# A change to a kernel

A Trainium2 kernel in Tile. Each change is traced through the code before it is run; then its result is given, and at the end why.

## The inputs

From the reference program:

~~~python
D_MODEL = 1024
BATCH = 1
SEQ = 1024
DEPTH = 2
GRID_W = 64
BLOCK_Q = 128
CHUNK = 128
ROPE_THETA = 10000.0
EPS = 1e-6
A_HEADS = 8
A_KV_HEADS = 2
A_HEAD_DIM = 64
A_WIDTH = A_HEADS * A_HEAD_DIM
A_KV_WIDTH = A_KV_HEADS * A_HEAD_DIM
B_GROUPS = 4
B_GROUP_DIM = 128
B_WIDTH = B_GROUPS * B_GROUP_DIM
M_HEADS = 4
M_HEAD_DIM = 128
M_WIDTH = M_HEADS * M_HEAD_DIM
MEM_LEN = 256
N_BRANCH = 3
BRANCH_WIDTH = 512
IN_SPLITS = (A_WIDTH, A_KV_WIDTH, A_KV_WIDTH, A_WIDTH,
             B_WIDTH, B_WIDTH, B_WIDTH,
             M_WIDTH, M_WIDTH,
             N_BRANCH * D_MODEL)
IN_WIDTH = sum(IN_SPLITS)
kernel_name = "hybrid_gqa_gmlp_memory_encoder"
_first_inputs = setup_inputs
_narrow_inputs = setup_inputs
~~~

The reference program's inputs, by name, type and shape:

~~~text
x: float32 [1, 1024, 1024]
mem: float32 [1, 256, 1024]
norm_g: float32 [2, 1024]
w_in: float32 [2, 1024, 6912]
q_norm_g: float32 [2, 64]
k_norm_g: float32 [2, 64]
sg_ln_g: float32 [2, 512]
sg_ln_b: float32 [2, 512]
w_s: float32 [2, 4, 128, 128]
b_s: float32 [2, 4, 128]
mem_norm_g: float32 [2, 1024]
w_mem_kv: float32 [2, 1024, 1024]
w_br: float32 [2, 3, 512, 1024]
w_out: float32 [2, 1024, 1024]
final_g: float32 [1024]
~~~

## The kernel

This version passes the check below.

~~~python
from contextlib import ExitStack
import concourse.bass as bass
import concourse.tile as tile
from concourse import mybir
from concourse.masks import make_identity
from concourse._compat import with_exitstack
F32 = mybir.dt.float32
F32R = mybir.dt.float32r
AF = mybir.ActivationFunctionType
ALU = mybir.AluOpType
AX = mybir.AxisListType
PSUM = bass.MemoryType.PSUM
P = 128
T = 1024
D = 1024
NT = T // P
KT = D // P
DEPTH = 2
EPS = 1e-6
GRID_W = 64
MEM = 256
NB = 3
IN_W = 6912
Q0, K0, V0, ZA0, UB0, VB0, ZB0, QM0, ZM0, G0 = 0, 512, 640, 768, 1280, 1792, 2304, 2816, 3328, 3840
MOVING = {1: "b11", 2: "b21", 3: "b22", 4: "t4", 5: "t1", 6: "t2", 7: "t3"}
PLACE = {1: -1, 6: 1, 2: 2, 7: 4, 5: 5, 4: 7, 3: 10}
EARLY = 4
AHEAD = 7
LEAD = 3
@with_exitstack
def trunk(ctx, tc, x_in, mem, norm_g, w_in, q_norm_g, k_norm_g, sg_ln_g, sg_ln_b, w_s, b_s,
          mem_norm_g, w_mem_kv, w_br, w_out, final_g, rope_t, out):
    nc = tc.nc
    const = ctx.enter_context(tc.tile_pool(name="const", bufs=1))
    slp = ctx.enter_context(tc.tile_pool(name="slp", bufs=15))
    wp = ctx.enter_context(tc.tile_pool(name="wp", bufs=8))
    rawp = ctx.enter_context(tc.tile_pool(name="rawp", bufs=2))
    b2p = ctx.enter_context(tc.tile_pool(name="b2p", bufs=18))
    sm = ctx.enter_context(tc.tile_pool(name="sm", bufs=4))
    dram = ctx.enter_context(tc.tile_pool(name="dram", bufs=1, space=bass.MemoryType.DRAM))
    ps_t = ctx.enter_context(tc.tile_pool(name="ps_t", bufs=2, space=PSUM))
    ps_m = ctx.enter_context(tc.tile_pool(name="ps_m", bufs=1, space=PSUM))
    def slab(shape=(P, 4, 512), dt=F32R):
        return slp.tile(list(shape), dt, name="s8", tag="s8")
    def wt(shape=(P, 4, 256), dt=F32R):
        return wp.tile(list(shape), dt, name="wt", tag="wt")
    def b2(dt=F32, shape=(P, 512)):
        return b2p.tile(list(shape), dt, name="b2", tag="b2")
    wide = [None]
    def psS(dt=F32):
        return wide[0].tile([P, 1024], dt, name="psS", tag="psS")
    def psB(dt=F32):
        return wide[0].tile([P, 512], dt, name="psB", tag="psB")
    scope = [ctx.enter_context(ExitStack())]
    def banks(n):
        scope[0].close()
        wide[0] = scope[0].enter_context(tc.tile_pool(name="ps%d" % n, bufs=n, space=PSUM, reuse_waits="tile"))
    def psT(dt=F32):
        return ps_t.tile([P, 512], dt, name="psT", tag="psT")
    def psM(dt=F32):
        return ps_m.tile([P, 512], dt, name="psM", tag="psM")
    def psA(dt=F32):
        return ps_m.tile([P, 512], dt, name="psA", tag="psA")
    def f32(ap):
        return ap.bitcast(F32)
    def pe(op):
        tc.stamp_issue_order_token(op.ins, "pe")
    def dma(out, in_):
        nc.sync.dma_start(out=out, in_=in_)
    eye = b2()[:, :P]
    make_identity(nc, eye)
    identr = const.tile([P, P], F32R, name="identr")
    nc.vector.tensor_copy(identr, eye)
    ident = f32(identr)
    mhalf = const.tile([P, 8], F32, name="mhalf")
    nc.vector.memset(mhalf, -0.5)
    def dt_(name, shape):
        return dram.tile(list(shape), F32, name=name)
    x_mid = dt_("x_mid", (T, D))
    def mm3(ps, sh, sl, mh, ml, start, stop, skip=False):
        pe(nc.tensor.matmul(ps, sh, mh, start=start, stop=False, skip_group_check=skip))
        pe(nc.tensor.matmul(ps, sh, ml, start=False, stop=False, skip_group_check=skip))
        pe(nc.tensor.matmul(ps, sl, mh, start=False, stop=stop, skip_group_check=skip))
    def turn(out, in_, idn=None):
        pe(nc.tensor.transpose(out, in_, ident if idn is None else idn))
    def split(h, l, src, scale=None, lo=None):
        lo = lo or nc.vector
        if scale is None:
            nc.scalar.copy(h, src)
            lo.tensor_tensor(out=l, in0=src, in1=f32(h), op=ALU.subtract)
        else:
            nc.scalar.activation(h, src, AF.Copy, scale=scale)
            return nc.vector.scalar_tensor_tensor(out=l, in0=src, scalar=scale, in1=f32(h),
                                                  op0=ALU.mult, op1=ALU.subtract)
    def rstd_of(ss, n, width):
        r = sm.tile([P, n], F32, name="rstd", tag="rstd%d" % n)
        with tc.high_priority(offset=300):
            nc.gpsimd.tensor_scalar(out=r, in0=ss, scalar1=1.0 / width, scalar2=EPS, op0=ALU.mult, op1=ALU.add)
            nc.gpsimd.tensor_tensor(out=r, in0=r, in1=mhalf[:, :n], op=ALU.pow)
        return r
    def rms_rows(x, gb, out=None):
        dump = wt((P, D), F32)
        ss = sm.tile([P, 1], F32, name="ss", tag="ss1")
        nc.scalar.activation(dump, x, AF.Square, accum_out=ss)
        r = rstd_of(ss, 1, D)
        nc.vector.scalar_tensor_tensor(out=x if out is None else out, in0=x, scalar=r, in1=gb, op0=ALU.mult, op1=ALU.mult)
    def fetch(src, c0, ncol, nk=KT, k0=0):
        raw = rawp.tile([P, nk, ncol], F32, name="raw", tag="raw")
        dma(raw, src[k0 * P:(k0 + nk) * P, c0:c0 + ncol].rearrange("(k p) n -> p k n", p=P))
        return raw
    def split_w(raw, lo=None):
        w = wt([P, 2] + [int(n) for n in raw.shape[1:]])
        tc.stamp_issue_order_token(nc.scalar.copy(w[:, 0], raw).ins, "cast")
        (lo or nc.gpsimd).tensor_tensor(out=w[:, 1], in0=raw, in1=f32(w[:, 0]), op=ALU.subtract)
        return w[:, 0], w[:, 1]
    kv_d = [dt_("kv_d%d" % l, (4, P, 4, MEM)) for l in range(DEPTH)]
    raw_kv = []
    wanted = [(l, n) for l in range(DEPTH) for n in range(4)]
    def get_kv():
        if wanted:
            l, n = wanted.pop(0)
            raw_kv.append(fetch(w_mem_kv[l], n * 256, 256))
    def memory(l):
        gb = wt((P, D), F32)
        rows = slab((P, 2, D), F32)
        dma(rows[:, 0], mem[0, :P])
        dma(gb, mem_norm_g[l].partition_broadcast(P))
        dma(rows[:, 1], mem[0, P:2 * P])
        yield
        for mt in range(2):
            rms_rows(rows[:, mt], gb)
        mTh, mTl = slab((P, KT, MEM)), slab((P, KT, MEM))
        for mt in range(2):
            for i in range(2):
                pt = psT()
                for j in range(4):
                    turn(pt[:, j * P:(j + 1) * P], rows[:, mt, (4 * i + j) * P:(4 * i + j + 1) * P])
                m = slice(mt * P, (mt + 1) * P)
                k = slice(4 * i, 4 * i + 4)
                split(mTh[:, k, m], mTl[:, k, m], pt.rearrange("p (k t) -> p k t", k=4))
        yield
        for n in range(4):
            raw = raw_kv.pop(0)
            get_kv()
            W = [split_w(raw[:, i:i + 2], nc.vector if i % 4 else nc.gpsimd) for i in range(0, KT, 2)]
            for j in range(2):
                ps = psB()[:, :256]
                c = slice(j * P, (j + 1) * P)
                for kt in range(KT):
                    wh, wl = W[kt // 2]
                    if n < 2:
                        mm3(ps, wh[:, kt % 2, c], wl[:, kt % 2, c], mTh[:, kt], mTl[:, kt], kt == 0, kt == KT - 1)
                    else:
                        mm3(ps, mTh[:, kt, c], mTl[:, kt, c], wh[:, kt % 2], wl[:, kt % 2], kt == 0, kt == KT - 1)
                s = b2(F32R, (P, 2, 256))
                split(s[:, 0], s[:, 1], ps)
                if n < 2:
                    dma(kv_d[l][2 * n + j, :, :2].rearrange("p a m -> p a m"), f32(s))
                else:
                    for h in range(2):
                        dma(kv_d[l][2 * (n - 2) + h, :, 2:, c], f32(s[:, :, h * P:(h + 1) * P]))
            yield
    class Tokens:
        def __init__(self):
            self.ops = {}
            self.later = []
        def get(self, name):
            if name not in self.ops:
                self.ops[name] = slab(), slab()
            return self.ops[name]
        def rest(self):
            return [z[2] for z in sorted(self.later, key=lambda z: (("t3", "t1", "t4").index(z[0]), z[1]))]
        def put(self, y, tt):
            c = slice((tt % 4) * P, (tt % 4 + 1) * P)
            pts = []
            for i in range(2):
                pt = (psM, psA)[i]() if tt % 2 else psT()
                for j in range(4):
                    turn(pt[:, j * P:(j + 1) * P], y[:, (4 * i + j) * P:(4 * i + j + 1) * P])
                pts.append(pt.rearrange("p (k t) -> p k t", k=4))
            if tt < 4:
                for i, name in enumerate(("b11", "b21")):
                    h, l = self.get(name)
                    split(h[:, :, c], l[:, :, c], pts[i])
                return
            four = (P, 4, P)
            tensor = nc.vector.tensor_tensor
            b12 = b2(F32, four)
            nc.scalar.copy(b12, pts[0])
            h, l = self.get("b22")
            split(h[:, :, c], l[:, :, c], pts[1])
            t1, t2, t3, t4 = (b2(F32, four) for _ in range(4))
            b11, b21 = (tuple(f32(z)[:, :, c] for z in self.get(n)) for n in ("b11", "b21"))
            tensor(out=t3, in0=pts[1], in1=b12, op=ALU.subtract)
            tensor(out=t1, in0=b12, in1=b11[0], op=ALU.subtract)
            tensor(out=t1, in0=t1, in1=b11[1], op=ALU.subtract)
            tensor(out=t2, in0=pts[1], in1=t1, op=ALU.subtract)
            h, l = self.get("t2")
            split(h[:, :, c], l[:, :, c], t2, lo=nc.gpsimd if tt < NT - 1 else nc.vector)
            tensor(out=t4, in0=b21[0], in1=t2, op=ALU.subtract)
            tensor(out=t4, in0=t4, in1=b21[1], op=ALU.add)
            def part(name, t):
                def step():
                    h, l = self.get(name)
                    split(h[:, :, c], l[:, :, c], t, lo=nc.gpsimd if tt % 2 else nc.vector)
                self.later.append((name, tt, step))
            for name, t in (("t3", t3), ("t1", t1), ("t4", t4)):
                part(name, t)
    def combos(quad):
        a11, a12, a21, a22 = (quad(j, k) for j in range(2) for k in range(2))
        tensor = nc.vector.tensor_tensor
        def part():
            return b2(F32, (P, 4, P))
        def rest():
            s1, s2 = part(), part()
            tensor(out=s1, in0=a21, in1=a22, op=ALU.add)
            tensor(out=s2, in0=s1, in1=a11, op=ALU.subtract)
            yield 6, split_w(s2)
            s3 = part()
            tensor(out=s3, in0=a11, in1=a21, op=ALU.subtract)
            yield 7, split_w(s3)
            s4 = part()
            tensor(out=s4, in0=a12, in1=s2, op=ALU.subtract)
            yield 5, split_w(s1)
            yield 4, split_w(a22)
            yield 3, split_w(s4)
        return a11, a12, rest()
    zbank = [0]
    class Block:
        def __init__(self, use):
            self.use = use
        def product(self, p, w, h):
            def mm(ps, start):
                for k in range(4):
                    mm3(ps, w[0][:, k], w[1][:, k], h[0][:, k], h[1][:, k], start and k == 0, k == 3, skip=True)
            def add(ps, t, o):
                with tc.high_priority(offset=400):
                    nc.vector.tensor_tensor(out=o, in0=ps, in1=t, op=ALU.add)
            if p == 1:
                self.X = psB()
                mm(self.X, True)
                self.c1 = b2()
                with tc.high_priority(offset=400):
                    nc.scalar.copy(self.c1, self.X)
            elif p == 6:
                self.Y = psB()
                mm(self.Y, True)
                self.u2 = b2()
                add(self.Y, self.c1, self.u2)
            elif p == 2:
                mm(self.X, False)
                self.use(0, 0, self.X, True)
            elif p == 7:
                mm(self.Y, False)
                self.u3 = b2()
                add(self.Y, self.c1, self.u3)
            elif p == 5:
                zbank[0] = 1 - zbank[0]
                self.Z = psM() if zbank[0] else psA()
                mm(self.Z, True)
                add(self.Z, self.u3, self.u3)
                self.use(1, 1, self.u3, False)
            elif p == 4:
                mm(self.Y, False)
                add(self.Y, self.c1, self.c1)
                self.use(1, 0, self.c1, False)
            else:
                mm(self.Z, False)
                add(self.Z, self.u2, self.u2)
                self.use(0, 1, self.u2, False)
    def half(th):
        return slice(th * 512, (th + 1) * 512)
    class Layer:
        def __init__(self, l):
            def d(name, *shape):
                return dt_(f"{name}{l}", shape)
            self.l = l
            self.proj = d("proj_d", 10, P, T)
            self.uz = d("uz_d", 4, P, T)
            self.za = d("za_d", 4, P, T)
            self.zm = d("zm_d", 4, P, T)
            self.qm = d("qm_d", 4, P, 2, T)
            self.g = d("g_d", 3 * KT, P, T)
            self.yb = d("yb_d", 4, P, 2, T)
            self.k = d("k_d", 2, P, 2, T)
            self.v = d("v_d", P, 2, NT, P)
            self.qs = d("qs_d", 2, NT, P, 512)
    def blocks(L):
        def silu2(z):
            t = b2()
            nc.scalar.activation(t, z, AF.Tanh, scale=0.5)
            nc.vector.scalar_tensor_tensor(out=t, in0=t, scalar=1.0, in1=z, op0=ALU.add, op1=ALU.mult)
            return t
        def keep(dst):
            def use(j, th, z, bank):
                if bank:
                    t = b2()
                    nc.scalar.copy(t, z)
                    z = t
                dma(dst[j][:, half(th)], z)
            return use
        def gate(dst):
            def use(j, th, z, bank):
                dma(dst[j][:, half(th)], silu2(z))
            return use
        def both(dst):
            got = {}
            def use(j, th, z, bank):
                got[j, th] = z
                if (0, th) in got and (1, th) in got:
                    a = silu2(got[1, th])
                    u = got[0, th]
                    (nc.gpsimd if th else nc.vector).tensor_tensor(out=a, in0=a, in1=u, op=ALU.mult)
                    dma(dst[:, half(th)], a)
            return use
        def parts(dst):
            def use(j, th, z, bank):
                h, lo = b2(F32R), b2(F32R)
                split(h, lo, z, lo=nc.vector if bank else nc.gpsimd)
                dma(dst[j][:, 0, half(th)], f32(h))
                dma(dst[j][:, 1, half(th)], f32(lo))
            return use
        def logit(dst):
            def use(j, th, z, bank):
                t = b2() if bank else z
                nc.scalar.activation(t, z, AF.Tanh, scale=0.5)
                dma(dst[j][:, half(th)], t)
            return use
        out = [(K0, V0, keep(L.proj[4:6]))]
        out += [(Q0 + i * 256, Q0 + i * 256 + P, keep(L.proj[2 * i:2 * i + 2])) for i in range(2)]
        out += [(UB0 + f * P, ZB0 + f * P, both(L.uz[f])) for f in range(4)]
        out += [(VB0 + i * 256, VB0 + i * 256 + P, keep(L.proj[6 + 2 * i:8 + 2 * i])) for i in range(2)]
        out += [(ZA0 + i * 256, ZA0 + i * 256 + P, gate(L.za[2 * i:2 * i + 2])) for i in range(2)]
        out += [(QM0 + i * 256, QM0 + i * 256 + P, parts(L.qm[2 * i:2 * i + 2])) for i in range(2)]
        out += [(ZM0 + i * 256, ZM0 + i * 256 + P, gate(L.zm[2 * i:2 * i + 2])) for i in range(2)]
        out += [(G0 + i * 256, G0 + i * 256 + P, logit(L.g[2 * i:2 * i + 2])) for i in range(12)]
        return out
    def in_proj(L, H, between, side, closing):
        todo = blocks(L)
        n = len(todo)
        seq = [(b + j, p) for b in range(0, EARLY, 2) for p in (1, 2) for j in range(2)]
        seq += [(b + j, p) for b in range(0, EARLY, 2) for p in (6, 7, 5, 4, 3) for j in range(2)]
        seq += sorted(((b, p) for b in range(EARLY, n) for p in PLACE), key=lambda z: 7 * z[0] + PLACE[z[1]])
        state = [Block(use) for _, _, use in todo]
        src = w_in[L.l]
        loads = [(todo[b][0], todo[b + 1][0]) for b in range(0, EARLY, 2)] + [z[:2] for z in todo]
        raws, rests, ops = [], {}, {}
        def get_raw():
            if loads:
                cols = loads.pop(0)
                raw = rawp.tile([P, KT, 2, P], F32, name="raw", tag="raw")
                if cols[1] == cols[0] + P:
                    dma(raw.rearrange("p k j n -> p k (j n)"), src[:, cols[0]:cols[0] + 2 * P].rearrange("(k p) n -> p k n", p=P))
                else:
                    for j, c in enumerate(cols):
                        dma(raw[:, :, j], src[:, c:c + P].rearrange("(k p) n -> p k n", p=P))
                raws.append(raw)
        def quad(raw):
            return lambda j, k: raw[:, 4 * k:4 * k + 4, j]
        def operand(b, p):
            if b < EARLY and p < 3:
                o = split_w(quad(raws[0])(b % 2, p - 1), nc.vector if p == 2 else nc.gpsimd)
                if b % 2 and p == 2:
                    raws.pop(0)
                    get_raw()
                return o
            if b not in rests:
                rests[b] = combos(quad(raws.pop(0)))
            if p < 3:
                return split_w(rests[b][p - 1])
            q, o = next(rests[b][2])
            assert q == p
            if p == 4:
                get_raw()
            return o
        get_raw()
        get_raw()
        made = 0
        running = []
        for i, (b, p) in enumerate(seq):
            while made < min(i + 1 + AHEAD, len(seq)):
                ops[seq[made]] = operand(*seq[made])
                made += 1
            state[b].product(p, ops.pop((b, p)), H.get(MOVING[p]))
            between(i)
            while side and side[0][0] <= i:
                running.append([i, side.pop(0)[1]])
            if i == len(seq) - 8:
                closing()
            for r in [r for r in running if r[0] <= i][:2]:
                m = next(r[1], None)
                if m is None:
                    running.remove(r)
                else:
                    r[0] = i + m
        assert not running and not side
    class Rope:
        def __init__(self, v, tab, nh, tt, out, sq):
            self.v, self.nh, self.out, self.sq = v, nh, out, sq
            self.cos, self.sin = tab[:, 0, tt], tab[:, 1, tt]
        def heads(self, t):
            return t.rearrange("p (h d) -> p h d", h=self.nh)
        def begin(self):
            nc.scalar.activation(self.sq, self.v, AF.Square)
            nc.vector.tensor_tensor(out=self.heads(self.out), in0=self.heads(self.v),
                                    in1=self.cos.unsqueeze(1).broadcast_to([P, self.nh, 64]), op=ALU.mult)
        def turn(self):
            nh = self.nh
            ss = sm.tile([P, nh], F32, name="ssq", tag="ssq%d" % nh)
            nc.vector.tensor_reduce(out=ss, in_=self.heads(self.sq), axis=AX.X, op=ALU.add)
            self.r = rstd_of(ss, nh, 64)
            v5 = self.v.rearrange("p (h a s f) -> p h a s f", h=nh, a=2, s=2)
            o5 = self.sq.rearrange("p (h a s f) -> p h a s f", h=nh, a=2, s=2)
            s5 = self.sin.rearrange("p (a s f) -> p a s f", a=2, s=2)
            for s in range(2):
                nc.vector.tensor_tensor(out=o5[:, :, :, s], in0=v5[:, :, :, 1 - s],
                                        in1=s5[:, :, s].unsqueeze(1).broadcast_to([P, nh, 2, 16]), op=ALU.mult)
            nc.vector.tensor_tensor(out=self.out, in0=self.out, in1=self.sq, op=ALU.add)
        def end(self):
            t3 = self.heads(self.out)
            nc.vector.tensor_tensor(out=t3, in0=t3, in1=self.r.unsqueeze(2).broadcast_to([P, self.nh, 64]), op=ALU.mult)
            return t3
    def rope_table(tab, gb, cs, scale):
        nc.vector.scalar_tensor_tensor(out=tab[:, 0], in0=cs[:, 0], scalar=scale, in1=gb.unsqueeze(1).broadcast_to([P, NT, 64]),
                                       op0=ALU.mult, op1=ALU.mult)
        g5 = gb.rearrange("p (a s f) -> p a s f", a=2, s=2)
        c5 = cs[:, 1].rearrange("p t (a s f) -> p t a s f", a=2, s=2)
        o5 = tab[:, 1].rearrange("p t (a s f) -> p t a s f", a=2, s=2)
        for a in range(2):
            for s in range(2):
                nc.vector.scalar_tensor_tensor(out=o5[:, :, a, s], in0=c5[:, :, a, s], scalar=scale,
                                               in1=g5[:, a, 1 - s].unsqueeze(1).broadcast_to([P, NT, 16]), op0=ALU.mult, op1=ALU.mult)
    tabs = [None]
    def tables(l):
        cs = wt((P, 2, NT, 64), F32)
        dma(cs, rope_t)
        t = b2()
        gains = [t[:, i * 64:(i + 1) * 64] for i in range(2)]
        dma(gains[0], k_norm_g[l].partition_broadcast(P))
        dma(gains[1], q_norm_g[l].partition_broadcast(P))
        yield 2
        tab = slab((P, 2, 2, NT, 64), F32)
        rope_table(tab[:, 0], gains[0], cs, 1.0)
        rope_table(tab[:, 1], gains[1], cs, 0.125)
        tabs[0] = tab[:, 0], tab[:, 1]
    def qkv(L, tt):
        t = slice(tt * P, (tt + 1) * P)
        qt, kt = b2(F32, (P, 4, P)), b2(F32, (P, 2, P))
        dma(qt, L.proj[0:4, :, t].rearrange("f p t -> p f t"))
        dma(kt, L.proj[4:6, :, t].rearrange("f p t -> p f t"))
        yield 4
        pt = psT()
        for f in range(2):
            turn(pt[:, f * P:(f + 1) * P], kt[:, f])
        kr = b2()
        nc.scalar.copy(kr[:, :256], pt[:, :256])
        pt = psT()
        for f in range(4):
            turn(pt[:, f * P:(f + 1) * P], qt[:, f])
        qr = b2()
        nc.scalar.copy(qr, pt)
        yield 1
        v = kr[:, P:2 * P].rearrange("p (g d) -> p g d", g=2)
        vs = b2(F32R, (P, 2, 2, 64))
        nc.scalar.copy(vs[:, :, 0], v)
        tabk, tabq = tabs[0]
        tmp = b2()
        k = Rope(kr[:, :P], tabk, 2, tt, tmp[:, :P], tmp[:, P:2 * P])
        q = Rope(qr, tabq, 8, tt, b2(), b2())
        k.begin()
        q.begin()
        yield 1
        nc.vector.tensor_tensor(out=vs[:, :, 1], in0=v, in1=f32(vs[:, :, 0]), op=ALU.subtract)
        dma(L.v[:, :, tt], f32(vs).rearrange("p g s d -> p g (s d)"))
        q.turn()
        k.turn()
        yield 1
        q, k = q.end(), k.end()
        yield 1
        ks = b2(F32R, (P, 2, 2, 2, 64))
        for s in range(2):
            nc.scalar.copy(ks[:, :, 0, s], k)
        qs = [b2(F32R, (P, 4, 2, 64)) for _ in range(2)]
        for g in range(2):
            nc.scalar.copy(qs[g][:, :, 0], q[:, 4 * g:4 * g + 4])
        yield 1
        for s in range(2):
            nc.vector.tensor_tensor(out=ks[:, :, 1, s], in0=k, in1=f32(ks[:, :, 0, s]), op=ALU.subtract)
        for g in range(2):
            nc.vector.tensor_tensor(out=qs[g][:, :, 1], in0=q[:, 4 * g:4 * g + 4], in1=f32(qs[g][:, :, 0]), op=ALU.subtract)
        yield 1
        pt = psT(F32R)
        for g in range(2):
            for i in range(2):
                turn(pt[:, (2 * g + i) * P:(2 * g + i + 1) * P], ks[:, g, i].rearrange("p s d -> p (s d)"), identr)
        o = b2(F32R)
        nc.scalar.copy(o, f32(pt))
        for g in range(2):
            dma(L.k[g, :, :, t], f32(o[:, g * 256:(g + 1) * 256]).rearrange("p (i t) -> p i t", i=2))
        yield 1
        for g in range(2):
            pt = psT(F32R)
            for h in range(4):
                turn(pt[:, h * P:(h + 1) * P], qs[g][:, h].rearrange("p s d -> p (s d)"), identr)
            o = b2(F32R)
            nc.scalar.copy(o, f32(pt))
            dma(L.qs[g, tt], f32(o))
    spat = [None]
    def spatial_consts(l):
        c = slab((P, 2048), F32)
        gbb = c[:, :1024].rearrange("p (i n) -> p i n", i=2)
        dma(gbb[:, 0], sg_ln_g[l].partition_broadcast(P))
        dma(gbb[:, 1], sg_ln_b[l].partition_broadcast(P))
        w = b2(F32, (P, 4, P))
        dma(w, w_s[l].rearrange("g p q -> p g q"))
        bs = b2(F32, (P, 4, P))
        dma(bs, b_s[l].partition_broadcast(P))
        yield 2
        pt = psT()
        for g in range(4):
            turn(pt[:, g * P:(g + 1) * P], w[:, g])
        wsT = wt((P, 4, 2, P))
        split(wsT[:, :, 0], wsT[:, :, 1], pt.rearrange("p (g q) -> p g q", g=4))
        spat[0] = gbb, wsT, bs
    def spatial(L, tt):
        t = slice(tt * P, (tt + 1) * P)
        vt, uz = b2(F32, (P, 4, P)), b2(F32, (P, 4, P))
        dma(vt, L.proj[6:10, :, t].rearrange("f p t -> p f t"))
        dma(uz, L.uz[:, :, t].rearrange("f p t -> p f t"))
        yield 4
        gbb, wsT, bs = spat[0]
        v = psT()
        for f in range(4):
            turn(v[:, f * P:(f + 1) * P], vt[:, f])
        st = sm.tile([P, 6], F32, name="st", tag="st")
        nc.vector.bn_stats(st, v)
        mv = sm.tile([P, 2], F32, name="mv", tag="mv")
        nc.vector.bn_aggr(mv, st)
        vn = b2()
        nc.vector.tensor_scalar(out=vn, in0=v, scalar1=mv[:, 0:1], scalar2=None, op0=ALU.subtract)
        r = rstd_of(mv[:, 1:2], 1, 1)
        yield 1
        nc.vector.scalar_tensor_tensor(out=vn, in0=vn, scalar=r, in1=gbb[:, 0], op0=ALU.mult, op1=ALU.mult)
        nc.vector.tensor_tensor(out=vn, in0=vn, in1=gbb[:, 1], op=ALU.add)
        yield 1
        vh, vl = b2(F32R), b2(F32R)
        nc.scalar.copy(vh, vn)
        yield 1
        nc.vector.tensor_tensor(out=vl, in0=vn, in1=f32(vh), op=ALU.subtract)
        yield 1
        m = b2(F32, (P, 4, P))
        for j in range(2):
            mx = psT()
            for g in range(2):
                c = slice((2 * j + g) * P, (2 * j + g + 1) * P)
                o = mx[:, g * 256:(g + 1) * 256]
                pe(nc.tensor.matmul(o, vh[:, c], wsT[:, 2 * j + g], start=True, stop=False))
                pe(nc.tensor.matmul(o[:, :P], vl[:, c], wsT[:, 2 * j + g, 0], start=False, stop=True))
            mx = mx.rearrange("p (g s q) -> p g s q", g=2, s=2)
            mj = m[:, 2 * j:2 * j + 2]
            nc.vector.tensor_tensor(out=mj, in0=mx[:, :, 1], in1=bs[:, 2 * j:2 * j + 2], op=ALU.add)
            nc.vector.tensor_tensor(out=mj, in0=mx[:, :, 0], in1=mj, op=ALU.add)
        nc.vector.tensor_tensor(out=m, in0=m, in1=uz, op=ALU.mult)
        yield 1
        y = b2(F32R, (P, 4, P)), b2(F32R, (P, 4, P))
        nc.scalar.activation(y[0], m, AF.Copy, scale=0.5)
        yield 1
        nc.vector.scalar_tensor_tensor(out=y[1], in0=m, scalar=0.5, in1=f32(y[0]), op0=ALU.mult, op1=ALU.subtract)
        for i in range(2):
            dma(L.yb[:, :, i, t].rearrange("f p t -> p f t"), f32(y[i]))
    def branch(L, n, y, merged, bank=psM, done=lambda d, th: None):
        first = n == 1
        closed = []
        raws = [fetch(w_br[L.l, n], 0, 512, 4)]
        W = {}
        def pieces(d0):
            if d0 < KT and d0 not in W:
                for j in range(2):
                    W[d0 + j] = split_w(raws[d0 // 4][:, :, (d0 % 4 + j) * P:(d0 % 4 + j + 1) * P])
        pieces(0)
        yield
        raws.append(fetch(w_br[L.l, n], 512, 512, 4))
        order = [(d0, th) for d0 in range(0, KT, 2) for th in range(2)]
        if not first:
            order.sort(key=lambda z: z[1])
        for d0, th in order:
            if th or not first:
                pieces(d0 + 2)
            for d in (d0, d0 + 1):
                wh, wl = W[d]
                t = b2()
                dma(t, L.g[n * KT + d][:, half(th)])
                up = bank()
                for kt in range(4):
                    mm3(up, wh[:, kt], wl[:, kt], y[th][0][:, kt], y[th][1][:, kt], kt == 0, kt == 3)
                    if kt < 3:
                        yield
                if first and len(merged) == d0 // 2:
                    merged.append(slab((P, 2, T), F32))
                m = merged[d0 // 2][:, d % 2, half(th)]
                o = m if first else t
                with tc.high_priority(offset=200):
                    op = nc.vector.scalar_tensor_tensor(out=o, in0=t, scalar=1.0, in1=up, op0=ALU.add, op1=ALU.mult)
                if n == 0:
                    tc.stamp_issue_order_token(op.ins, "merge")
                if not first:
                    nc.gpsimd.tensor_tensor(out=m, in0=m, in1=t, op=ALU.add)
                closed.append((d, th))
                if len(closed) > 2:
                    done(*closed.pop(0))
                yield
        for z in closed:
            done(*z)
    def cross(L, after):
        kv = []
        def heads(i):
            s = slab((P, 2, 4, MEM))
            dma(f32(s), kv_d[L.l][2 * i:2 * i + 2].rearrange("h p a m -> p h a m"))
            kv.extend((s[:, 0], s[:, 1]))
        sc = P ** -0.5
        units = [(h, th) for th in range(2) for h in range(4)]
        y = []
        ps = {}
        def load(h, th):
            q = b2(F32R), b2(F32R)
            for i in range(2):
                dma(f32(q[i]), L.qm[h][:, i, half(th)])
            return q
        def scores(i, qh, ql):
            h, th = units[i]
            S = psS()
            for i0 in range(2):
                pair = [(slice(j * P, (j + 1) * P), S[:, j * MEM:(j + 1) * MEM]) for j in (i0, i0 + 2)]
                for t, o in pair:
                    pe(nc.tensor.matmul(o, qh[:, t], kv[h][:, 0], start=True, stop=False))
                    pe(nc.tensor.matmul(o, qh[:, t], kv[h][:, 1], start=False, stop=False))
                for t, o in pair:
                    pe(nc.tensor.matmul(o, ql[:, t], kv[h][:, 0], start=False, stop=True))
            nm = sm.tile([P, 4], F32, name="nm4", tag="nm4")
            nc.vector.tensor_reduce(out=nm, in_=S.rearrange("p (i m) -> p i m", i=4), axis=AX.X, op=ALU.max, negate=True)
            nc.vector.tensor_scalar(out=nm, in0=nm, scalar1=sc, scalar2=None, op0=ALU.mult)
            p = ps[i] = wt((P, T), F32)
            sums = sm.tile([P, 4], F32, name="sums4", tag="sums4")
            for j in range(4):
                o = slice(j * MEM, (j + 1) * MEM)
                nc.scalar.activation(p[:, o], S[:, o], AF.Exp, bias=nm[:, j:j + 1], scale=sc, accum_out=sums[:, j:j + 1])
            nc.vector.reciprocal(sums, sums)
            for j in range(4):
                o = slice(j * MEM, (j + 1) * MEM)
                nc.gpsimd.tensor_scalar(out=p[:, o], in0=p[:, o], scalar1=sums[:, j:j + 1], scalar2=1.0, op0=ALU.mult, op1=ALU.mult)
        def turned(i):
            p = ps.pop(i)
            parts = []
            for mt in range(2):
                pt = psT()
                for j in range(4):
                    turn(pt[:, j * P:(j + 1) * P], p[:, j * MEM + mt * P:j * MEM + (mt + 1) * P])
                parts.append((b2(F32R), b2(F32R)))
                split(*parts[mt], pt)
            return parts
        def values(i, parts):
            h, th = units[i]
            z = b2()
            dma(z, L.zm[h][:, half(th)])
            acc = psA()
            for mt in range(2):
                m = slice(mt * P, (mt + 1) * P)
                mm3(acc, kv[h][:, 2, m], kv[h][:, 3, m], *parts[mt], mt == 0, mt == 1)
            if len(y) == th:
                y.append((slab(), slab()))
            nc.vector.tensor_tensor(out=z, in0=acc, in1=z, op=ALU.mult)
            split(y[th][0][:, h], y[th][1][:, h], z, 0.5)
        def more(n):
            for _ in range(n):
                next(fill, None)
        q = load(*units[0])
        heads(0)
        fill = yield
        heads(1)
        for i in range(len(units) + 1):
            if i < len(units):
                scores(i, *q)
                if i + 1 < len(units):
                    q = load(*units[i + 1])
            more(4)
            if i:
                parts = turned(i - 1)
                more(4)
                values(i - 1, parts)
            if i == len(units) - 1:
                after(y)
        for _ in fill:
            pass
        yield
    def attention(L, fill, after):
        kS = []
        V = None
        def keys(g):
            s = slab((P, 2, T))
            dma(f32(s), L.k[g])
            kS.append(s)
        keys(0)
        qSs = {}
        def query(g, tt):
            q = b2(F32R, (P, 4, P))
            dma(f32(q), L.qs[g, tt].rearrange("p (h t) -> p h t", h=4))
            qSs[g, tt] = q
        query(0, 0)
        V = slab((P, 2, NT, P))
        dma(f32(V), L.v)
        units = [(g, tt, pr) for g in range(2) for tt in range(NT) for pr in range(2)]
        n = len(units)
        pp, chunks, accs, o, y = {}, {}, {}, {}, {}
        def scores(k, hh):
            g, tt, pr = units[k]
            qS = qSs[g, tt]
            h = 2 * pr + hh
            S = psS()
            for b in range(2):
                s = half(b)
                pe(nc.tensor.matmul(S[:, s], qS[:, h], kS[g][:, 0, s], start=True, stop=False))
                pe(nc.tensor.matmul(S[:, s], qS[:, h], kS[g][:, 1, s], start=False, stop=True))
            nm = sm.tile([P, 1], F32, name="nm", tag="nm")
            nc.vector.tensor_reduce(out=nm, in_=S, axis=AX.X, op=ALU.max, negate=True)
            if hh == 0:
                pp[k] = slab((P, 2, T), F32)
            p = pp[k][:, hh]
            sums = sm.tile([P, 1], F32, name="sums", tag="sums")
            nc.scalar.activation(p, S, AF.Exp, bias=nm, accum_out=sums)
            nc.vector.reciprocal(sums, sums)
            nc.gpsimd.tensor_scalar(out=p, in0=p, scalar1=sums, scalar2=1.0, op0=ALU.mult, op1=ALU.mult)
        def turned(G):
            k, c = divmod(G, 4)
            pt = psT()
            for j in range(2):
                for h in range(2):
                    kt = 2 * c + j
                    turn(pt[:, (2 * j + h) * P:(2 * j + h + 1) * P], pp[k][:, h, kt * P:(kt + 1) * P])
            chunks[G] = b2(F32R), b2(F32R)
            with tc.high_priority(offset=100):
                split(*chunks[G], pt)
        def weigh(G):
            k, c = divmod(G, 4)
            g, tt, pr = units[k]
            if c == 0:
                accs[k] = psA()
            acc = accs[k]
            for i, pv in enumerate(chunks.pop(G)):
                for j in range(2):
                    pe(nc.tensor.matmul(acc[:, :256], V[:, g, 2 * c + j], pv[:, j * 256:(j + 1) * 256],
                                        start=c + i + j == 0, stop=c == 3 and i + j == 2))
            if c < 3:
                return
            if g not in o:
                o[g] = slab((P, 2, T), F32)
            b = b2()
            both, tmp = b[:, :256], b[:, 256:256 + P]
            nc.scalar.copy(both, acc[:, :256])
            t = slice(tt * P, (tt + 1) * P)
            ob = o[g][:, pr]
            nc.scalar.copy(tmp[:64], both[64:, :P])
            nc.scalar.copy(tmp[64:], both[:64, P:])
            nc.gpsimd.tensor_tensor(out=ob[:64, t], in0=both[:64, :P], in1=tmp[:64], op=ALU.add)
            nc.gpsimd.tensor_tensor(out=ob[64:, t], in0=both[64:, P:], in1=tmp[64:], op=ALU.add)
        def finish(f, th):
            s = half(th)
            sz = b2()
            dma(sz, L.za[f][:, s])
            if th not in y:
                y[th] = slab(), slab()
            of = o[f // 2][:, f % 2, s]
            nc.vector.tensor_tensor(out=of, in0=of, in1=sz, op=ALU.mult)
            split(y[th][0][:, f], y[th][1][:, f], of, 0.5)
        for i in range(1, 3):
            query(*units[2 * i][:2])
        yield
        todo = [(k, hh) for k in range(n) for hh in range(2)]
        for i in range(5):
            scores(*todo.pop(0))
            next(fill, None)
        for G in range(LEAD):
            turned(G)
        for G in range(4 * n):
            k, c = divmod(G, 4)
            weigh(G)
            if G + LEAD < 4 * n:
                turned(G + LEAD)
            if todo and c % 2 == 0:
                scores(*todo.pop(0))
            if k % 2 == 0 and c == 0 and k + 6 < n:
                query(*units[k + 6][:2])
            if G == 24:
                keys(1)
            if G == 4 * n - 12:
                after(y)
            if G in FINISH:
                finish(*FINISH[G])
            if G * 9 // 16 < (G + 1) * 9 // 16:
                next(fill, None)
        for _ in fill:
            pass
        for f, th in FINISH_LAST:
            finish(f, th)
    def out_proj(L, mT, x_src, half_done, done, after, resident):
        xt = {}
        def load(c):
            W = []
            for k0 in (0, 4):
                raw = fetch(w_out[L.l], c * 512, 512, 4, k0)
                W += [split_w(raw[:, i], nc.vector if i % 2 else nc.gpsimd) for i in range(4)]
            return W
        def rows(i):
            return slice(2 * i * P, (2 * i + 2) * P)
        def pair(i, cs=slice(0, D)):
            xt[i] = slab((P, 2, D), F32)
            dma(xt[i][:, :, cs], x_src[rows(i), cs].rearrange("(i p) d -> p i d", p=P))
        def products(op, tt, W, kts):
            t = slice((tt % 4) * P, (tt % 4 + 1) * P)
            for kt in kts:
                h, l = mT[tt // 4][kt // 4]
                wh, wl = W[kt]
                mm3(op, h[:, kt % 4, t], l[:, kt % 4, t], wh, wl, kt == 0, kt == KT - 1)
        def add(op, x):
            nc.vector.tensor_tensor(out=x, in0=op, in1=x, op=ALU.add)
        W = load(0)
        for th in range(2):
            if resident:
                pair(2 * th)
                pair(2 * th + 1)
            xs = []
            for i in range(4):
                tt = 4 * th + i
                if resident:
                    xs.append(xt[tt // 2][:, tt % 2, :512])
                else:
                    xs.append(b2())
                    dma(xs[i], x_src[tt * P:(tt + 1) * P, :512])
            ops = [psM(), psA(), psB(), psB()] if th else [psB() for _ in range(4)]
            steps = [(kt, i) for kt in range(KT) for i in range(4)]
            if th:
                steps.sort(key=lambda z: z[1])
            for kt, i in steps:
                products(ops[i], 4 * th + i, W, [kt])
                if kt == KT - 1:
                    tt = 4 * th + i
                    add(ops[i], xs[i])
                    half_done(tt, xs[i])
                    if not resident:
                        dma(x_mid[tt * P:(tt + 1) * P, :512], xs[i])
        W = load(1)
        for tt in range(NT):
            if not resident and tt % 2 == 0:
                pair(tt // 2, slice(512, D))
                dma(xt[tt // 2][:, :, :512], x_mid[rows(tt // 2), :512].rearrange("(i p) d -> p i d", p=P))
            op = psB()
            products(op, tt, W, range(KT))
            x = xt[tt // 2][:, tt % 2]
            add(op, x[:, 512:])
            done(tt, x)
            after(tt)
    banks(4)
    H = Tokens()
    gb = wt((P, D), F32)
    x0 = {}
    def take_x(i):
        s = slab((P, 2, D), F32)
        dma(s, x_in[0, 2 * i * P:(2 * i + 2) * P].rearrange("(i p) d -> p i d", p=P))
        x0[2 * i], x0[2 * i + 1] = s[:, 0], s[:, 1]
    def norm_x(tt):
        rms_rows(x0[tt], gb)
    def second_half(H, put):
        done = []
        def between(i):
            if i in (0, 2):
                put(NT - 2 + i // 2)
            for step in [z for z in H.rest() if z not in done][:2 if i else 0]:
                done.append(step)
                step()
        return between
    def put_x(tt):
        H.put(x0.pop(tt), tt)
    mems = [memory(0), memory(1)]
    next(mems[0])
    get_kv()
    take_x(0)
    dma(gb, norm_g[0].partition_broadcast(P))
    get_kv()
    take_x(1)
    next(mems[0])
    next(mems[0])
    next(mems[1])
    norm_x(0)
    next(mems[0])
    put_x(0)
    norm_x(1)
    take_x(2)
    next(mems[0])
    put_x(1)
    norm_x(2)
    take_x(3)
    next(mems[1])
    next(mems[0])
    put_x(2)
    norm_x(3)
    next(mems[1])
    put_x(3)
    norm_x(4)
    norm_x(5)
    next(mems[1])
    norm_x(6)
    next(mems[1])
    put_x(4)
    norm_x(7)
    next(mems[1])
    put_x(5)
    between = second_half(H, put_x)
    for l in range(DEPTH):
        L = Layer(l)
        side = [(4, tables(l))]
        side += [(27 + 9 * tt, qkv(L, tt)) for tt in range(NT)]
        side += [(95, spatial_consts(l))]
        side += [(103 + 9 * tt, spatial(L, tt)) for tt in range(NT)]
        xatt = cross(L, lambda y: start_m(y))
        in_proj(L, H, between, side, lambda: next(xatt))
        merged = []
        banks(2)
        yb = []
        for th in range(2):
            s = slab(), slab()
            for i in range(2):
                dma(f32(s[i]), L.yb[:, :, i, half(th)].rearrange("f p t -> p f t"))
            yb.append(s)
        later = []
        def start(*g):
            later.extend(g)
            for x in g:
                next(x)
        b_fill = branch(L, 1, yb, merged)
        next(b_fill)
        def start_m(y):
            m = branch(L, 2, y, merged)
            start(m, attention(L, m, lambda y: start(branch(L, 0, y, merged, psB, turned))))
        mT = [[None, None], [None, None]]
        def turned(d, th):
            if mT[th][d // 4] is None:
                mT[th][d // 4] = slab(), slab()
            h, l = mT[th][d // 4]
            tc.stamp_issue_order_token(split(h[:, d % 4], l[:, d % 4], merged[d // 2][:, d % 2, half(th)], 0.5).ins, "merge")
        xatt.send(b_fill)
        for _ in later.pop():
            pass
        banks(4)
        for _ in later.pop():
            pass
        part = []
        def square(x, name, bufs=None):
            ss = sm.tile([P, 1], F32, name=name, tag=name, bufs=bufs or 4)
            nc.scalar.activation(b2(), x, AF.Square, accum_out=ss)
            return ss
        def first_half(tt, x):
            ss = square(x, "ssp", NT)
            nc.gpsimd.tensor_scalar(out=ss, in0=ss, scalar1=1.0 / D, scalar2=EPS, op0=ALU.mult, op1=ALU.add)
            part.append(ss)
        def rstd(tt, x):
            r = sm.tile([P, 1], F32, name="rstd", tag="rstd1")
            ss = square(x[:, 512:], "ss1")
            with tc.high_priority(offset=300):
                nc.gpsimd.tensor_scalar(out=r, in0=ss, scalar1=1.0 / D, scalar2=part[tt], op0=ALU.mult, op1=ALU.add)
                nc.gpsimd.tensor_tensor(out=r, in0=r, in1=mhalf[:, :1], op=ALU.pow)
            return r
        gb = slab((P, D), F32)
        if l + 1 < DEPTH:
            dma(gb, norm_g[l + 1].partition_broadcast(P))
            H = Tokens()
            rows = {}
            def done(tt, x):
                dma(x_mid[tt * P:(tt + 1) * P, 512:], x[:, 512:])
                r = rstd(tt, x)
                nc.vector.scalar_tensor_tensor(out=x, in0=x, scalar=r, in1=gb, op0=ALU.mult, op1=ALU.mult)
                rows[tt] = x
            def after(tt):
                if tt > 1:
                    H.put(rows.pop(tt - 2), tt - 2)
            out_proj(L, mT, x_in[0], first_half, done, after, False)
            between = second_half(H, lambda tt: H.put(rows.pop(tt), tt))
        else:
            dma(gb, final_g.partition_broadcast(P))
            def half_done(tt, x):
                first_half(tt, x)
                nc.gpsimd.tensor_tensor(out=x, in0=x, in1=gb[:, :512], op=ALU.mult)
            def done(tt, x):
                r = rstd(tt, x)
                nc.scalar.activation(x[:, :512], x[:, :512], AF.Copy, scale=r)
                nc.vector.scalar_tensor_tensor(out=x[:, 512:], in0=x[:, 512:], scalar=r, in1=gb[:, 512:], op0=ALU.mult, op1=ALU.mult)
                for c in range(2):
                    cs = slice(c * 512, (c + 1) * 512)
                    dma(out[0, tt * P:(tt + 1) * P, cs], x[:, cs])
            out_proj(L, mT, x_mid, half_done, done, lambda tt: None, True)
FINISH = {110: (0, 0), 112: (1, 0), 115: (0, 1), 118: (1, 1), 121: (2, 0), 124: (3, 0)}
FINISH_LAST = ((2, 1), (3, 1))
_INS = ['x', 'mem', 'norm_g', 'w_in', 'q_norm_g', 'k_norm_g', 'sg_ln_g', 'sg_ln_b', 'w_s', 'b_s',
        'mem_norm_g', 'w_mem_kv', 'w_br', 'w_out', 'final_g']
def _rope_tables():
    import numpy as np
    t = np.arange(T)
    inv = (np.float32(10000.0) ** (-np.arange(16, dtype=np.float32) / np.float32(16))).astype(np.float32)
    ang = np.stack([(t // GRID_W).astype(np.float32)[:, None] * inv, (t % GRID_W).astype(np.float32)[:, None] * inv], 1)
    c, s = np.cos(ang), np.sin(ang)
    cos = np.stack([c, c], 2).reshape(T, 64).astype(np.float32)
    sin = np.stack([-s, s], 2).reshape(T, 64).astype(np.float32)
    return np.ascontiguousarray(np.stack([cos, sin]).reshape(2, NT, P, 64).transpose(2, 0, 1, 3))
def kernel(**inputs):
    import numpy as _np
    import concourse.bacc as _bacc
    import concourse.tile as _tile
    from concourse import mybir as _mybir
    from concourse.bass_utils import run_bass_kernel_spmd as _run
    nc = _bacc.Bacc("TRN2", target_bir_lowering=False, num_devices=1)
    arrays, args = {}, []
    given = {n: _np.ascontiguousarray(inputs[n]) for n in _INS}
    given["rope"] = _rope_tables()
    for name, a in given.items():
        arrays[f"in_{name}_dram"] = a
        args.append(nc.dram_tensor(f"in_{name}_dram", a.shape, _mybir.dt.from_np(a.dtype), kind="ExternalInput").ap())
    args.append(nc.dram_tensor("out_0_dram", (1, T, D), F32, kind="ExternalOutput").ap())
    with _tile.TileContext(nc) as tc:
        trunk(tc, *args)
    r = _run(nc, [arrays], core_ids=[0])
    return r.results[0]["out_0_dram"]
~~~

## The check

Each version is built for the chip and then run in the instruction-level simulator with its race detector on. The run must end, and the outputs must be finite and agree with the reference within bounds. A version can fail by a data race, a semaphore race, a deadlock, NaN or inf, wrong values, a read of memory that it has not written, or a refusal by the build. The simulator fills memory that was never written with NaN and refuses most reads of bytes that still belong to an earlier tile. Tile gives a tile its slot at its first write; tiles of one tag take their slots in the order in which the code first writes them, while other ready work may be reordered; a deadlock over slots is found when the kernel is built.

## Change 1, to the kernel above

~~~diff
--- before.py
+++ after.py
@@ -24,7 +24,7 @@
 Q0, K0, V0, ZA0, UB0, VB0, ZB0, QM0, ZM0, G0 = 0, 512, 640, 768, 1280, 1792, 2304, 2816, 3328, 3840
 MOVING = {1: "b11", 2: "b21", 3: "b22", 4: "t4", 5: "t1", 6: "t2", 7: "t3"}
 PLACE = {1: -1, 6: 1, 2: 2, 7: 4, 5: 5, 4: 7, 3: 10}
-EARLY = 4
+EARLY = 6
 AHEAD = 7
 LEAD = 3
 @with_exitstack
@@ -174,7 +174,7 @@
             c = slice((tt % 4) * P, (tt % 4 + 1) * P)
             pts = []
             for i in range(2):
-                pt = (psM, psA)[i]() if tt % 2 else psT()
+                pt = psT()
                 for j in range(4):
                     turn(pt[:, j * P:(j + 1) * P], y[:, (4 * i + j) * P:(4 * i + j + 1) * P])
                 pts.append(pt.rearrange("p (k t) -> p k t", k=4))
@@ -196,13 +196,13 @@
             tensor(out=t1, in0=t1, in1=b11[1], op=ALU.subtract)
             tensor(out=t2, in0=pts[1], in1=t1, op=ALU.subtract)
             h, l = self.get("t2")
-            split(h[:, :, c], l[:, :, c], t2, lo=nc.gpsimd if tt < NT - 1 else nc.vector)
+            split(h[:, :, c], l[:, :, c], t2, lo=nc.vector)
             tensor(out=t4, in0=b21[0], in1=t2, op=ALU.subtract)
             tensor(out=t4, in0=t4, in1=b21[1], op=ALU.add)
             def part(name, t):
                 def step():
                     h, l = self.get(name)
-                    split(h[:, :, c], l[:, :, c], t, lo=nc.gpsimd if tt % 2 else nc.vector)
+                    split(h[:, :, c], l[:, :, c], t, lo=nc.gpsimd if name == "t4" else nc.vector)
                 self.later.append((name, tt, step))
             for name, t in (("t3", t3), ("t1", t1), ("t4", t4)):
                 part(name, t)
@@ -873,7 +873,7 @@
         def between(i):
             if i in (0, 2):
                 put(NT - 2 + i // 2)
-            for step in [z for z in H.rest() if z not in done][:2 if i else 0]:
+            for step in [z for z in H.rest() if z not in done][:1 if i > 2 else 0]:
                 done.append(step)
                 step()
         return between
~~~

### Trace

1. The hunks, in order.
 - `EARLY = 6`: alters `seq`, `loads` and the `b < EARLY` branch of `operand`; touches psB slots (pool `ps4`), b2 tiles, `raws`.
 - `put`: odd `tt` now takes `psT()` instead of psM/psA.
 - The low part of t2 is made on Vector for every `tt`.
 - `part.step`: GpSimd only for "t4".
 - `between`: one step per trip from i = 3, instead of two from i = 1.

2. `put` with `pt = psT()`. The tag has two slots, and one put takes both. For `tt < 4` they are read by `split`; for `tt >= 4`, `pts[0]` is read by the b12 copy and `pts[1]` by the b22 split, t3 and t2. Every reader follows in code and needs no later psT, so the next put only waits. The bank change closes.

3. Engines. The t2 split reads b2 tile t2 and slab h, both SBUF, on Vector. "t4" on GpSimd reads SBUF only, so the rule that GpSimd cannot touch PSUM is respected. The outputs are slabs. Legal.

4. `between`. The last puts are at i = 0 and 2. `rest()` sorts t3, t1, t4, with four tiles each (tt 4..7). One per trip gives t3 at i = 3..6, t1 at 7..10, t4 at 11..14. Are they written before use? With `EARLY = 6` the p = 1, 2 products occupy indices 0..11; p6 sits at 12, 13, p7 at 14, 15, p5 at 16, 17, p4 at 18, 19. t3 is needed at 14, t1 at 16, t4 at 18, and each is complete earlier. `between(14)` runs after product 14, which uses t3 only. The order closes.

5. Raw loads for `EARLY = 6`. `loads` starts with three pairs, then every block. Two are fetched first; products (1,2), (3,2), (5,2) each pop one and fetch one. After the third pop `raws` holds blocks 0 and 1, just what the p6 operands pop. The two rawp slots suffice.

6. PSUM space under `banks(4)`: ps_t has 2 banks, psM and psA 1 each, psB 4 slots of one bank, making 8. How many psB tiles are alive at once? `X` is first written at p = 1 and `Y` at p = 6. `Y` is last read by the `add` at p = 4. The last reader of `X` depends on `use`.

7. The list in `blocks`: 0 is K/V, 1 and 2 are Q (all `keep`), and 3..6 are `both(L.uz[f])`. `keep` copies the bank to b2 at once (`nc.scalar.copy(t, z)`), so X0, X1, X2 are free after p = 2. `both` stores `got[j, th] = z` and reads `u = got[0, th]` only when `(1, th)` has arrived. For th = 0 that is `self.use(1, 0, self.c1, False)`, in p = 4. So X of a `both` block stays in PSUM from p = 1 to p = 4.

8. Does the old `EARLY = 4` agree? Only block 3 is early among the `both` blocks: X3 plus two Y of a pair is 3 of 4 slots. Beyond EARLY, X of b, Y of b and X of b+1 (at 7b+6, before p4 at 7b+7) are 3. Consistent with passing.

9. New order by hand. i = 0..3: X0, X1 written, then freed. i = 4..7: X2 freed, X3 kept. i = 8..11: X4 and X5 written, both kept, as blocks 4 and 5 are `both`. Three slots are held. i = 12, block 0 p6: Y0 takes the fourth. i = 13, block 1 p6: `self.Y = psB()` needs a fifth.

10. Can any slot free before Y1's first matmul? Y0 is last read after block 0's p4, index 18. X3 waits for block 3's p4, index 29; X4 and X5 for indices 38 and 39. Could those matmuls move ahead? `pe(...)` stamps each matmul with the token "pe", which holds code order on that engine, and p4 itself accumulates into Y0 after p7 at index 14. All four releases lie behind a matmul that must follow Y1's. The cycle has no exit.

11. b2, briefly: six c1 tiles plus the t1 and t4 tiles still waiting press on 18 slots too. Any failure there would also be a wait on slots, so it need not be counted.

12. Ranking: the psB shortage at index 13 of layer 0 holds on every schedule that keeps the PE order, and slot allocation finds it at build time. The other hunks close. The forecast is a deadlock over psB slots, with X3, X4, X5 and Y0 held while Y1 waits.

Verdict before the run: it deadlocks (chance of passing: 3 in 100).

### Result

The version deadlocked.

~~~text
DeadlockException: Deadlock detected!
Tile s8_3609 (needed by I-3610, InstDMACopy from kernel.py::69) is waiting for a slot of tag 's8' (without tag= or offset=, a tile's tag is its name) of pool 'slp' (bufs=15); all of that tag's slots are held by s8_1125, s8_1126, s8_1204, s8_1232, s8_1233, s8_1316, s8_1317, s8_321, s8_322, s8_325, s8_326, s8_837, s8_838, s8_849, s8_850.
Tile psB_1346 (needed by I-1347, InstMatmult from kernel.py::81) is waiting for a slot of tag 'psB' (without tag= or offset=, a tile's tag is its name) of pool 'ps4' (bufs=4); all of that tag's slots are held by psB_1163, psB_1241, psB_1263, psB_1326.
Tile wt_1363 (needed by I-1364, InstTensorCopy from kernel.py::113) is waiting for a slot of tag 'wt' (without tag= or offset=, a tile's tag is its name) of pool 'wp' (bufs=8); all of that tag's slots are held by wt_1184, wt_1217, wt_1238, wt_1260, wt_1282, wt_1299, wt_1320, wt_1343.
Tile raw_1505 (needed by I-1506, InstDMACopy from kernel.py::69) is waiting for a slot of tag 'raw' (without tag= or offset=, a tile's tag is its name) of pool 'rawp' (bufs=2); all of that tag's slots are held by raw_1302, raw_1323.
If the tiles on a line above must be live at the same time, raise bufs= for their tag or give some of them another tag.
  line 1026, in kernel: with _tile.TileContext(nc) as tc:
~~~

## Trying a fix

Steps 9 and 10 found it: psB_1346 is Y1; psB_1163, psB_1241, psB_1263 and psB_1326 are X3, X4, X5 and Y0. The early group needs at most one `both` block. `EARLY = 6` also moves block 2's p4 to index 28, after `qkv` reads `L.proj` at 27.

~~~diff
--- before.py
+++ after.py
@@ -329,6 +329,6 @@
         out = [(K0, V0, keep(L.proj[4:6]))]
         out += [(Q0 + i * 256, Q0 + i * 256 + P, keep(L.proj[2 * i:2 * i + 2])) for i in range(2)]
+        out += [(VB0 + i * 256, VB0 + i * 256 + P, keep(L.proj[6 + 2 * i:8 + 2 * i])) for i in range(2)]
         out += [(UB0 + f * P, ZB0 + f * P, both(L.uz[f])) for f in range(4)]
-        out += [(VB0 + i * 256, VB0 + i * 256 + P, keep(L.proj[6 + 2 * i:8 + 2 * i])) for i in range(2)]
         out += [(ZA0 + i * 256, ZA0 + i * 256 + P, gate(L.za[2 * i:2 * i + 2])) for i in range(2)]
         out += [(QM0 + i * 256, QM0 + i * 256 + P, parts(L.qm[2 * i:2 * i + 2])) for i in range(2)]
@@ -918,5 +918,5 @@
         L = Layer(l)
         side = [(4, tables(l))]
-        side += [(27 + 9 * tt, qkv(L, tt)) for tt in range(NT)]
+        side += [(28 + 9 * tt, qkv(L, tt)) for tt in range(NT)]
         side += [(95, spatial_consts(l))]
         side += [(103 + 9 * tt, spatial(L, tt)) for tt in range(NT)]
~~~

Blocks 0 to 4 now use `keep`; only X5 stays, so X5 and two Y tiles fill three of four psB slots. At 28, `qkv` follows block 2's p4 store of half 0; the last one ends at 102, before `spatial` at 103. The risk is b2: in strict code order trip 6 reaches 19 tiles against 18, but the last t3 split is ready and can free one earlier. Slabs total 15 of 15. Chance of passing: 84 in 100.

The patched version passed the check.

The pass confirms the order of `blocks` and the start at 28 together, not on a chip; neither was run alone. Nothing of the change is lost. "needs at most one `both` block" is false: two X and two Y also fill four slots. "Slabs total 15 of 15" omits `spatial_consts` at 95, a sixteenth in code order until `tab` is last read at 97. The start, still a literal, should follow from `EARLY`.

## Why change 1 failed

A slot is freed only after its tile's last reader, by Tile's release rule, and the "pe" stamps keep matmuls in code order. All four releases lay behind Y1's matmul. Before the change, `EARLY = 4` left one early `both` block. It also put block 2's p 4 at index 24, ahead of the first `qkv`: a read traced before its write does not wait for it.

On a chip. The build stops while the instructions are being ordered, so no program exists and nothing reaches a chip.

The trace in hindsight. Steps 7, 9 and 10 decided it, and their indices 12, 13, 18, 29, 38 and 39 recount correctly, as does the eight-bank total of step 6. The message does not name X or Y; that mapping, which the try states flatly, is likely from code order. On step 11, the message has no b2 line, and the patched version passed with six blocks early. The trace followed `EARLY` into the operands and banks but not into `side`, whose first `qkv` reads `L.proj` at 27, before block 2's p4 at 28. The deadlock came first, so no run shows that read failing.

To carry over. When a change starts more blocks early, count the PSUM tiles that each block's `use` callback keeps until a later product, and, wherever the tag's slots are all held, check that a release can come before the next tile's first matmul in the stamped order. Then check each fixed start index against the new index of the writes it reads.
